# A change to a kernel

A Trainium2 kernel in raw Bass. Each change is traced through the code before it is run; then its result is given, and at the end why.

## The inputs

From the reference program:

~~~python
D_MODEL = 2048
BATCH = 1
SEQ = 256
DEPTH = 1
DEC_BATCH = 8
DEC_SEQ = 4
PAST_LEN = 2048
PAGE_SIZE = 128
N_HEADS = 16
HEAD_DIM = 64
ATTN_WIDTH = N_HEADS * HEAD_DIM
POOL_WIDTH = D_MODEL - ATTN_WIDTH
IN_WIDTH = 3 * ATTN_WIDTH + POOL_WIDTH
POOL_WINDOWS = (2, 4, 8, 16)
N_POOL_GROUPS = len(POOL_WINDOWS)
POOL_GROUP_WIDTH = POOL_WIDTH // N_POOL_GROUPS
POOL_BUF = max(POOL_WINDOWS) - 1
DILATED = ((128, 1), (512, 4), (2048, 16))
MAX_WINDOW = max(w for w, _ in DILATED)
QBLOCK = 128
NUM_BUCKETS = 32
MAX_DISTANCE = MAX_WINDOW
N_GROUPS = 4
EXPERTS_PER_GROUP = 4
N_EXPERTS = N_GROUPS * EXPERTS_PER_GROUP
TOP_K_INNER = 2
D_EXPERT = 512
EPS = 1e-6
SCALE = HEAD_DIM ** -0.5
NEG_INF = -1e30
kernel_name = 'hymba_pool_dilated_hmoe_step'
_drawn_inputs = setup_inputs
def setup_inputs(seed: int = 0) -> dict:
    key = jax.random.key(seed)
    ks = jax.random.split(key, 24)
    win_buf = min(MAX_WINDOW, PAST_LEN)
    nrm = jax.random.normal
    def w(k, shape, fan_in):
        return nrm(k, shape, jnp.float32) * fan_in ** -0.5
    return {
        'x_prompt': nrm(ks[0], (BATCH, SEQ, D_MODEL), jnp.float32),
        'x_sample': nrm(ks[1], (DEC_BATCH, DEC_SEQ, D_MODEL), jnp.float32),
        'cache_k': nrm(ks[2], (DEPTH, DEC_BATCH, win_buf, N_HEADS, HEAD_DIM), jnp.float32),
        'cache_v': nrm(ks[3], (DEPTH, DEC_BATCH, win_buf, N_HEADS, HEAD_DIM), jnp.float32),
        'state_pool': nrm(ks[4], (DEPTH, DEC_BATCH, POOL_BUF, POOL_WIDTH), jnp.float32),
        'rel_bias': 0.5 * nrm(ks[5], (NUM_BUCKETS, N_HEADS), jnp.float32),
        'ln1_w': 1.0 + 0.1 * nrm(ks[6], (DEPTH, D_MODEL), jnp.float32),
        'w_in': w(ks[7], (DEPTH, D_MODEL, IN_WIDTH), D_MODEL),
        'q_norm_w': 1.0 + 0.1 * nrm(ks[8], (DEPTH, HEAD_DIM), jnp.float32),
        'k_norm_w': 1.0 + 0.1 * nrm(ks[9], (DEPTH, HEAD_DIM), jnp.float32),
        'w_pool': w(ks[10], (DEPTH, N_POOL_GROUPS, POOL_GROUP_WIDTH, POOL_GROUP_WIDTH), POOL_GROUP_WIDTH),
        'pool_scale': 1.0 + 0.1 * nrm(ks[11], (DEPTH, POOL_WIDTH), jnp.float32),
        'w_o': w(ks[12], (DEPTH, D_MODEL, D_MODEL), D_MODEL),
        'ln2_w': 1.0 + 0.1 * nrm(ks[13], (DEPTH, D_MODEL), jnp.float32),
        'w_router_group': w(ks[14], (DEPTH, D_MODEL, N_GROUPS), D_MODEL),
        'b_router_group': 0.01 * nrm(ks[15], (DEPTH, N_GROUPS), jnp.float32),
        'w_router_expert': w(ks[16], (DEPTH, D_MODEL, N_EXPERTS), D_MODEL),
        'b_router_expert': 0.01 * nrm(ks[17], (DEPTH, N_EXPERTS), jnp.float32),
        'w_gate': w(ks[18], (DEPTH, N_EXPERTS, D_MODEL, D_EXPERT), D_MODEL),
        'w_up': w(ks[19], (DEPTH, N_EXPERTS, D_MODEL, D_EXPERT), D_MODEL),
        'w_down': w(ks[20], (DEPTH, N_EXPERTS, D_EXPERT, D_MODEL), D_EXPERT),
    }
def setup_inputs(seed=0):
    import zlib
    import numpy as np
    out = dict(_drawn_inputs(seed))
    spreads = {}
    factors = {'q_norm_w': 2.925, 'b_router_group': 64.0, 'b_router_expert': 9.675}
    for name, (base, spread) in spreads.items():
        noise = np.random.default_rng([zlib.crc32(name.encode()), seed]).standard_normal(out[name].shape)
        drawn = base * np.exp(spread * noise) if base else spread * noise
        out[name] = __import__('jax').numpy.asarray(drawn.astype(out[name].dtype))
    for name, factor in factors.items():
        out[name] = (out[name] * factor).astype(out[name].dtype)
    return out
~~~

## The kernel

This version passes the check below. Parts that the changes do not touch are left out, as marked.

~~~python
from contextlib import ExitStack
import math
import numpy as np
import concourse.bass as bass
from concourse import mybir
from concourse.alu_op_type import AluOpType as ALU
F32 = mybir.dt.float32
I32 = mybir.dt.int32
BF16 = mybir.dt.bfloat16
ACT = mybir.ActivationFunctionType
AX = mybir.AxisListType
P = 128
D = 2048
DC = D // P
SEQ, DEC_B, DEC_T, PAST = 256, 8, 4, 2048
NS = DEC_B * DEC_T
TOK = SEQ + NS
CHUNKS = [(0, 128), (128, 128), (256, 32)]
# ... lines 19 to 57 left out
def shape_constants():
# ... lines 59 to 74 left out
    for b in range(DEC_B):
# ... lines 76 to 81 left out
    for g, w in enumerate(POOL_W):
# ... lines 83 to 85 left out
        for b in range(DEC_B):
# ... lines 87 to 95 left out
    eye = np.eye(P, dtype=np.float32)
# ... lines 97 to 99 left out
    out["c_eye"] = np.concatenate([eye, eye[::-1], own], axis=1).copy()
# ... lines 101 to 105 left out
    for k, (t0, n) in enumerate(CHUNKS):
        r[:, 5 * P + k] = TOK - t0 - np.arange(P)
        r[:n, 5 * P + 3 + k] = 1.0
        r[:, 5 * P + 6 + k] = TOK + np.arange(P)
    out["c_route"] = r
    return out
class Steps:
    def __init__(self, eng, sem):
        self.eng, self.sem, self.n = eng, sem, 0
# ... lines 115 to 118 left out
    def settle(self):
        self.eng.wait_ge(self.sem, self.n if self.turn is None else self.turn + self.n)
# ... lines 121 to 130 left out
def build(nc, a, o, ctx):
    def sb(name, shape, dt=F32):
        return ctx.enter_context(nc.sbuf_tensor(name, shape, dt))
    def sem(name):
        return ctx.enter_context(nc.semaphore(name))
    ring = sb("ring", [P, SLOTS, SLOT])
    HT = sb("HT", [P, DC * TOK])
    X = sb("X", [P, 3 * D])
    Z = sb("Z", [P, 3 * IN_W])
    eye2 = sb("eye2", [P, 2 * P + 8])
    small = sb("small", [P, 16 + 16 + 128 + 8 + 16 * 20 + 20 + 16])
# ... lines 142 to 145 left out
    ln2R = sb("ln2R", [P, DC])
    gates = sb("gates", [P, (NQ + 4) * GV])
    PS = ctx.enter_context(nc.psum_tensor("PS", [P, 8, TILE], F32))
    KT, QK, zT = aux[:, 0:AW], aux[:, AW:AW + 768], aux[:, 3200:3200 + 2 * TOK]
    SF = aux[:, 1792:3200].rearrange("p (a n) -> p a n", n=P)
    hT = HT[:, :].rearrange("p (c t) -> p c t", t=TOK)
    x_rows = X[:, :].rearrange("p (c d) -> p c d", d=D)
    z = Z[:, :].rearrange("p (c n) -> p c n", n=IN_W)
    eye, flip = eye2[:, 0:P], eye2[:, P:2 * P]
    own4, own32 = eye2[:, 2 * P:2 * P + 4], eye2[:, 2 * P + 4:2 * P + 8]
    ln1T, ln2T = small[:, 0:16], small[:, 16:32]
    qkw = small[:, 32:160].rearrange("p (w d) -> p w d", d=HD)
    pscale = small[:, 160:168]
    wr = small[:, 168:488].rearrange("p (c n) -> p c n", n=20)
    rb = small[:, 488:508]
    relP = small[0:33, 508:524]
    sq_tmp = X[:, 0:2048]
    near_k = X[:, 2048:3072]
    gS = SF[0:H, 0:3, :].rearrange("p a n -> p (a n)")
    k_tile = [v.rearrange("p (s n) -> p s n", n=AW) for v in (ring[:, 4, 0:3 * AW], ring[:, 5, 0:3 * AW], X[:, 3072:6144])]
    q_tile = [ring[:, 4 + n, 3 * AW:4 * AW] for n in range(2)]
    Qall = QK[:, 0:512].rearrange("p (a n) -> p a n", n=64)
    kTn = QK[:, 512:768].rearrange("p (a n) -> p a n", n=NS)
    xT = Z[:, 6144:6144 + DC * TOK].rearrange("p (c t) -> p c t", t=TOK)
    c_keys, relB = Z[64:105, 3 * IN_W - P - KCOLS:3 * IN_W - P], Z[64:105, 3 * IN_W - P:3 * IN_W]
    Pf = SF[:, :, :].rearrange("p a n -> p (a n)")
    near_s = [Z[:, 3584 + 256 * n:3840 + 256 * n] for n in range(2)]
    PTm = X[:, 0:3584].rearrange("p (s b n) -> p s b n", b=DEC_B, n=64)
    PTn = X[:, 3584:4096].rearrange("p (b n) -> p b n", n=64)
    state = X[0:DEC_B * BUF, 4096:5120]
    OS = X[:, 5120:5376]
    qT, kT = X[:, 5376:5632], X[:, 5632:5888]
    PP = Pf[:, 0:768].rearrange("p (b n) -> p b n", b=2)
    PPT = QK[:, :].rearrange("p (b n) -> p b n", b=2)
    v_new = KT[:, :]
    part, fold = zT[:, 0:TILE], aux[:, 3776:3776 + NS]
    dT = [zT[:, :].rearrange("p (b t) -> p b t", b=2), ring[:, 3, 3 * AW:3 * AW + 2 * TOK].rearrange("p (c t) -> p c t", t=TOK)]
    v_tile = [ring[:, 2 * n:2 * n + 2, :].rearrange("p a n -> p (a n)")[:, 0:7 * AW].rearrange(
        "p (s n) -> p s n", n=AW) for n in range(2)]
    T = ring[:, 4, :].rearrange("p (h n) -> p h n", h=H)
    c_one = ring[0:33, 5, 0:384]
    c_pool = ring[:, 5, 0:1792]
    wpool = ring[:, 5, 1792:3840].rearrange("p (g c e) -> p g c e", g=4, c=2)
# ... lines 189 to 195 stand in the diff
    GS = [gates[:, (NQ + 2 + n) * GV:(NQ + 3 + n) * GV] for n in range(2)]
    XG = [X[:, n * D:(n + 1) * D] for n in range(2)]
    HTG = [v.rearrange("p (c t) -> p c t", t=4 * CAP) for v in (HT[:, 0:4096], Z[:, 4096:8192])]
    OUT = [Z[:, 8192 + 2048 * n:10240 + 2048 * n] for n in range(2)]
    SGT = [Z[:, 256 * n:256 * n + 256].rearrange("p (h t) -> p h t", t=P) for n in range(2)]
    SIL, HID = Z[:, 512:1024], Z[:, 1024:1536]
    HIDT = Z[:, 1536:2048].rearrange("p (f t) -> p f t", t=P)
    SR, SG = Z[:, 3200:3456], Z[:, 3456:3712]
    selb = [ranks[:, 2 * P + 12 + 16 * c:2 * P + 28 + 16 * c] for c in range(PASSES)]
    slot_no = route[:, 2 * P + 1:2 * P + 1 + CAP]
    g_scr = nc.dram_tensor("g_scr", (H, 384), F32).ap()
    q_scr = nc.dram_tensor("q_scr", (NS, AW), F32).ap()
    near_scr = nc.dram_tensor("near_scr", (P, 512), F32).ap()
    xT_scr = nc.dram_tensor("xT_scr", (P, DC * TOK), F32).ap()
    x1_scr = nc.dram_tensor("x1_scr", (TOK, D), F32).ap()
    landed = [sem(f"landed{s}") for s in range(SLOTS + 3)]
    x_in = [sem(f"x_in{k}") for k in range(3)]
    eye_in, const_in, state_in, ln2_in = sem("eye_in"), sem("const_in"), sem("state_in"), sem("ln2_in")
    one_in, keys_in, T_in, pool_in = (sem(n) for n in ("one_in", "keys_in", "T_in", "pool_in"))
    g_stored, route_in = sem("g_stored"), sem("route_in")
    x1_stored, x1_last = sem("x1_stored"), sem("x1_last")
    xT_kept, xT_stored, xT_in = sem("xT_kept"), sem("xT_stored"), [sem(f"xT_in{g}") for g in range(4)]
    stored, pstored = sem("stored"), sem("pstored")
    dve_step, act_step = sem("dve_step"), sem("act_step")
    squares, root_in, roots = sem("squares"), sem("root_in"), sem("roots")
    h_turned, h_moved = sem("h_turned"), sem("h_moved")
    rms_ready = sem("rms_ready")
    bias_mm, g_ready = sem("bias_mm"), sem("g_ready")
    proj_done, z_moved, part_moved, fold_ready, fold_done = (
        sem(n) for n in ("proj_done", "z_moved", "part_moved", "fold_ready", "fold_done"))
    normed = sem("normed")
    k_in, q_in = [sem(f"k_in{n}") for n in range(3)], [sem(f"q_in{n}") for n in range(2)]
    q_stored, near_in, k_used, q_zero = sem("q_stored"), sem("near_in"), sem("k_used"), sem("q_zero")
    sTq, sTk, sTq_moved, sTk_moved = (sem(n) for n in ("sTq", "sTk", "sTq_moved", "sTk_moved"))
    near_zero, near_out, near_back = sem("near_zero"), [sem(f"near_out{n}") for n in range(2)], sem("near_back")
    kt_turned, ktn, near_done, near_moved, new_done, new_moved = (
        sem(n) for n in ("kt_turned", "ktn", "near_done", "near_moved", "new_done", "new_moved"))
    scored, sm_in, sm_exp, sm_norm, sm_turned, ptn_moved, ptm_moved = (
        sem(n) for n in ("scored", "sm_in", "sm_exp", "sm_norm", "sm_turned", "ptn_moved", "ptm_moved"))
    v_in = [sem(f"v_in{n}") for n in range(2)]
    vn_in, o_zero, o_done, os_moved, sOT, ot_moved = (
        sem(n) for n in ("vn_in", "o_zero", "o_done", "os_moved", "sOT", "ot_moved"))
    d_done, d_moved, y_done, y_moved = (sem(n) for n in ("d_done", "d_moved", "y_done", "y_moved"))
    pT, qk_moved, pS, s_added, p_negmax, p_exp, p_inv, p_norm = (
        sem(n) for n in ("pT", "qk_moved", "pS", "s_added", "p_negmax", "p_exp", "p_inv", "p_norm"))
# ... lines 241 to 246 stand in the diff
    idx_copied, pool_turn, rows_ready = sem("idx_copied"), sem("pool_turn"), sem("rows_ready")
    targets_ready = sem("targets_ready")
    gathered = [sem(f"gathered{n}") for n in range(2)]
    part_done, part_added, half_out = (sem(n) for n in ("part_done", "part_added", "half_out"))
    piece_in = [sem(f"piece_in{n}") for n in range(3)]
    scattered = [sem(f"scattered{n}") for n in range(2)]
    htg_turned, htg_moved, gs_ready = (sem(n) for n in ("htg_turned", "htg_moved", "gs_ready"))
    sr_ready, sgt_done, sgt_moved, sel_ready, erank_done, combined, out_moved = (
        sem(n) for n in ("sr_ready", "sgt_done", "sgt_moved", "sel_ready", "erank_done", "combined", "out_moved"))
    g0_used, u0_used, d0_used = sem("g0_used"), sem("u0_used"), sem("d0_used")
    gate_done, up_done, sil_ready, hid_ready = sem("gate_done"), sem("up_done"), sem("sil_ready"), sem("hid_ready")
    hidT_done, hidT_moved, down_done, out_rows = sem("hidT_done"), sem("hidT_moved"), sem("down_done"), sem("out_rows")
    w_in_t = a["w_in"][0].rearrange("(c p) n -> p c n", p=P)
    w_o_t = a["w_o"][0].rearrange("(c p) n -> p c n", p=P)
    xp_t = a["x_prompt"][0].rearrange("(c p) d -> p c d", p=P)
    xs_t = a["x_sample"].rearrange("b t d -> (b t) d")
    def load_half(q, w_t, col, par, half):
        s = 2 * par + half
        q.dma_start(ring[:, s, :].rearrange("p (c n) -> p c n", n=TILE),
                    w_t[:, half * 8:half * 8 + 8, col:col + TILE]).then_inc(landed[s], 16)
    def load_columns(q, w_t, col, par):
        for half in range(2):
            load_half(q, w_t, col, par, half)
    def mid_rows(q, name, b, dst, done):
        q.dma_start(dst, a[name][0, b, PAST - 512:PAST - NEAR].rearrange("(s p) h d -> p s (h d)", p=P)).then_inc(done, 16)
    def far_rows(q, name, b, dst, done):
        src = a[name][0, b, 0:PAST - 512].rearrange("(s x j) h d -> x s j (h d)", j=16, x=32)
# ... lines 274 to 303 left out
    def _(sp):
# ... lines 305 to 313 left out
        sp.dma_start(relB[0:32].rearrange("p (b h) -> p b h", h=H),
                     a["small"][0:32, 572:588].unsqueeze(1).to_broadcast([32, DEC_B, H])).then_inc(keys_in, 16)
# ... lines 316 to 331 left out
        for n in range(3, 2 * DEC_B):
# ... lines 333 to 337 left out
        for n in range(2):
            sp.wait_ge(near_out[n], 16 * 4 * DEC_B // 2)
        sp.dma_start(Pf[:, 0:512], near_scr).then_inc(near_back, 16)
        sp.wait_ge(near_moved, DEC_B)
# ... lines 342 to 349 left out
        sp.wait_ge(k_used, 2 * DEC_B - 1)
        sp.dma_start(state, a["state_pool"][0].rearrange("b r n -> (b r) n")).then_inc(state_in, 16)
        sp.wait_ge(k_used, 2 * DEC_B)
# ... lines 353 to 360 left out
        for b in range(2, DEC_B):
            sp.wait_ge(o_done, b - 1)
            values(b)
        sp.wait_ge(o_done, DEC_B - 1)
        load_columns(sp, w_o_t, 0, 0)
        sp.wait_ge(xT_stored, 16 * 4)
        sp.wait_ge(o_done, DEC_B)
        sp.wait_ge(y_done, 8)
        for g in range(4):
            c0, c1 = 4 * g * TOK, 4 * (g + 1) * TOK
            sp.dma_start(X[:, c0:c1], xT_scr[:, c0:c1]).then_inc(xT_in[g], 16)
        load_columns(sp, w_o_t, TILE, 1)
        sp.wait_ge(pO, PAIRS)
        sp.wait_ge(sOT, DEC_B)
# ... lines 375 to 380 left out
        def experts(it, par8):
# ... lines 382 to 408 left out
            for k in range(4):
                for j in range(12):
# ... lines 411 to 414 left out
                    elif i == 2:
                        sp.wait_ge(o_done, DEC_B)
# ... lines 417 to 439 left out
        most = sp.value_load(pidx[0:1, 52:53], min_val=0, max_val=2 * TOK)
# ... lines 441 to 446 left out
    def _(pool):
# ... lines 448 to 450 left out
        for r in range(4):
            for q in range(DC // RUN):
                pool.dma_start(ln2R[32 * r:32 * r + 32, RUN * q:RUN * q + RUN].unsqueeze(2),
                               a["small"][:, 16 + 4 * q + r:17 + 4 * q + r].rearrange("(p c) n -> p c n", c=RUN),
                               allow_slow_non_contiguous=True).then_inc(ln2_in, 16)
        for b in range(DEC_B):
# ... lines 457 to 471 left out
        for b in range(DEC_B):
# ... lines 473 to 479 left out
        def gather(n, at=None):
            at = 53 + 2 * n if at is None else at
            pool.indirect_dma_start(
                out=XG[n], out_offset=None, in_=x1_scr,
                in_offset=bass.IndirectOffsetOnAxis(ap=pidx[:, at:at + 1], axis=0),
                bounds_check=TOK - 1, oob_is_err=False,
            ).then_inc(gathered[n], 16)
        def scatter_columns(half):
            to = bass.IndirectOffsetOnAxis(ap=pidx[:, 57:58], axis=0)
            return pool.indirect_dma_start(out=o["y"].rearrange("t (h d) -> (t h) d", h=2), out_offset=to,
                                           in_=XG[1][:, half * D // 2:(half + 1) * D // 2], in_offset=None,
                                           element_offset=half * D // 2, bounds_check=2 * TOK - 1, oob_is_err=False)
        def scatter(n, added):
            to = bass.IndirectOffsetOnAxis(ap=pidx[:, 54 + 2 * n:55 + 2 * n], axis=0)
            if added:
                return pool.indirect_dma_start(out=o["y"], out_offset=to, in_=XG[n], in_offset=None,
                                               compute_op=ALU.add, bounds_check=TOK - 1, oob_is_err=False)
            return pool.indirect_dma_start(out=o["y"], out_offset=to, in_=XG[n], in_offset=None,
                                           bounds_check=TOK - 1, oob_is_err=False)
# ... lines 499 to 520 left out
        pool.wait_ge(pstored, 16 * (1 + DEC_B))
# ... lines 522 to 524 left out
        pool.dma_start(x1_scr[SEQ:TOK, D - P:D], z[0:NS, 2, D - P:D]).then_inc(x1_last, 16)
# ... lines 526 to 534 left out
        most = pool.value_load(pidx[0:1, 52:53], min_val=0, max_val=2 * TOK)
# ... lines 536 to 558 left out
    def _(act):
        act.dma_start(eye2[:, :], a["c_eye"]).then_inc(eye_in, 16)
        act.dma_start(small[:, 0:508], a["small"][:, 0:508]).then_inc(const_in, 16)
        act.dma_start(small[:, 508:524], a["small"][:, 572:588]).then_inc(const_in, 16)
# ... lines 563 to 571 left out
        for n in range(12):
            g, (t0, m) = n % 4, CHUNKS[ORDER[n // 4]]
# ... lines 574 to 576 left out
            act.activation(xT[:, 4 * g:4 * g + 4, t0:t0 + m],
                           PS[:, TURN_BANKS[n % 4], 0:4 * m].rearrange("p (c t) -> p c t", c=4),
                           ACT.Copy).then_inc(xT_kept, 1)
# ... lines 580 to 582 left out
        act.activation(gS, PS[0:H, 5, 0:384], ACT.Copy).then_inc(g_ready, 1)
# ... lines 584 to 595 left out
        def near_turned(b):
            for g in range(2):
                act.wait_ge(kt_turned, 2 * b + g + 1)
                act.activation(KT[:, g * TILE:(g + 1) * TILE], PS[:, 6 + g, :], ACT.Copy).then_inc(ktn, 1)
            if b + 1 < DEC_B:
                near_rows(act, "cache_k", b + 1, near_k, near_in)
        def near_scores(b):
# ... lines 603 to 605 left out
            act.activation(near_s[b % 2], PS[:, 5, 0:256], ACT.Copy).then_inc(near_moved, 1)
        act.sem_inc(z_moved, 3)
        act.wait_ge(rms_ready, 1)
        for g in range(32):
            nb, r = g // 4, g % 4
            if r == 1:
                if nb == 7:
                    for n in range(2):
                        act.wait_ge(near_out[n], 16 * 4 * DEC_B // 2)
                chunk_out(nb, 0, 0, proj_done, 3 * nb + 1)
                act.wait_ge(proj_done, 3 * nb + 2)
                act.activation(part, PS[:, 2, :], ACT.Copy).then_inc(part_moved, 1)
# ... lines 618 to 623 left out
            if g == 0:
                act.wait_ge(xT_kept, 12)
                for n in range(4):
                    act.dma_start(xT_scr[:, 4 * n * TOK:4 * (n + 1) * TOK].rearrange("p (c t) -> p c t", t=TOK),
# ... lines 628 to 630 left out
            if g == 10:
                act.wait_ge(sTq, 1)
                act.wait_ge(q_zero, 1)
                for e in range(2):
                    r = slice(64 * e, 64 * e + 64)
                    act.activation(Qall[r].rearrange("p a (b e t) -> p (a b) e t", e=2, t=4)[:, :, e, :],
                                   PS[r, 6, 0:256].rearrange("p (x t) -> p x t", t=4), ACT.Copy).then_inc(sTq_moved, 1)
# ... lines 638 to 643 left out
            if g == 21:
# ... lines 645 to 647 left out
                act.activation(stat[:, 112:113], eye[:, 0:1], ACT.Exp).then_inc(tables_in, 1)
            if g == 25:
                act.wait_ge(sTk, 1)
                act.activation(kTn, PS[:, 5, 256:512].rearrange("p (a t) -> p a t", t=NS), ACT.Copy).then_inc(sTk_moved, 1)
            if g == 27:
                act.wait_ge(new_done, 1)
                act.activation(SF[:, 7, :].rearrange("p (b a e) -> p b a e", a=PAIRS, e=2),
                               PS[:, 5, 128:256].rearrange("p (a b e) -> p b a e", b=DEC_B, e=2),
                               ACT.Copy).then_inc(new_moved, 1)
# ... lines 657 to 661 left out
        act.activation(PTn.rearrange("p b (h t) -> p t b h", t=4),
                       PS[:, 5, :].rearrange("p (t b h) -> p t b h", t=4, h=H), ACT.Copy).then_inc(ptn_moved, 1)
        def heads_turned(i):
            act.wait_ge(pT, i + 1)
            act.activation(qT, PS[:, 6, 0:256], ACT.Copy, scale=SCALE).then_inc(qk_moved, 1)
            act.activation(kT, PS[:, 6, 256:512], ACT.Copy).then_inc(qk_moved, 1)
        def pool_out(k):
            act.wait_ge(y_done, k + 1)
            act.activation(hT[:, 8 + k, :], PS[:, 7, 0:TOK], ACT.Identity, scale=pscale[:, k:k + 1]).then_inc(y_moved, 1)
        heads_turned(0)
        for i in range(PAIRS):
# ... lines 673 to 675 left out
            act.activation(dT[i // 2 % 2][:, i % 2, :], PS[:, 7, 0:TOK], ACT.Copy).then_inc(d_moved, 1)
            act.wait_ge(p_negmax, i + 1)
            for par in range(2):
                for q, (c0, c1) in enumerate(((0, 128), (128, 384))):
                    n = 2 * par + q
                    act.activation(PP[:, par, c0:c1], PP[:, par, c0:c1], ACT.Exp, bias=stat[:, 68 + n:69 + n],
                                   accum_out=stat[:, 76 + n:77 + n]).then_inc(p_exp, 1)
            if i + 1 < PAIRS:
                heads_turned(i + 1)
            act.wait_ge(o_done, i + 1)
            act.wait_ge(sOT, i)
            act.activation(OS, PS[:, 4, 0:256], ACT.Copy).then_inc(os_moved, 1)
            act.wait_ge(pPT, i + 1)
            act.activation(PPT, PS[:, 0:2, 0:384], ACT.Copy).then_inc(ppt_moved, 1)
            if i >= 2:
                pool_out(i - 2)
            act.wait_ge(pO, i + 1)
            act.activation(hT[:, i, 0:SEQ], PS[:, 4, 256:512], ACT.Copy).then_inc(po_moved, 1)
        for k in range(6, 8):
            pool_out(k)
        act.wait_ge(root_in, 7)
        act.activation(stat[:, 113:114], eye[:, 0:1], ACT.Sqrt).then_inc(tables_in, 1)
        for t in range(5):
            c0, c1 = (t * TILE, min(t * TILE + TILE, D - P)) if t < 4 else (D - P, D)
            for k, (t0, m) in enumerate(CHUNKS):
                act.wait_ge(rows_moved, 3 * t + k + 1 if t < 4 else (13, 13, 14)[k])
                act.activation(z[0:m, k, D + c0:D + c1], z[0:m, k, c0:c1], ACT.Square,
                               accum_out=stat[0:m, 140 + 5 * k + t:141 + 5 * k + t]).then_inc(squares, 1)
            if t < 4:
                act.dma_start(x1_scr[0:SEQ, c0:c1].rearrange("(c p) d -> p c d", p=P),
# ... lines 706 to 712 stand in the diff
            act.wait_ge(exp_in, n + 1)
            v = R[:, 60:72] if n == 0 else R[:, 132:135]
            act.activation(v, v, ACT.Exp).then_inc(expd, 1)
        def prepared(n, nth):
            act.wait_ge(sgt_done, nth)
            act.activation(SGT[n], PS[:, 7, 0:256].rearrange("p (h t) -> p h t", t=P), ACT.Copy).then_inc(sgt_moved, 1)
        def experts(it, last=False):
            for k in range(4):
                if k % 2 and not (last and k == 3):
                    prepared(1 - k // 2, it * 2 + (k // 2 + 2))
                act.wait_ge(gate_done, it * 4 + (k + 1))
                act.activation(SIL, PS[:, 0, :], ACT.Silu).then_inc(sil_ready, 1)
                act.wait_ge(hidT_done, it * 4 + (k + 1))
                act.activation(HIDT, PS[:, 2, :].rearrange("p (f t) -> p f t", t=P), ACT.Copy).then_inc(hidT_moved, 1)
                for q in range(4):
                    if q < 3:
                        act.wait_ge(down_part, it * 12 + (3 * k + q + 1))
                    else:
                        act.wait_ge(down_done, it * 4 + (k + 2))
                    act.activation(OUT[k % 2][:, q * TILE:(q + 1) * TILE], PS[:, 3 + q, :], ACT.Copy).then_inc(out_moved, 1)
        act.wait_ge(x1_stored, 16 * 8)
        act.wait_ge(x1_last, 32)
        prepared(0, 1)
        experts(0)
        experts(1, last=True)
        act.wait_ge(idx_ready, 1)
        most = act.value_load(pidx[0:1, 52:53], min_val=0, max_val=2 * TOK)
# ... lines 740 to 745 left out
    def _(pe):
        def mm(out, lhsT, rhs, start, stop):
            return pe.matmul(out, lhsT, rhs, start=start, stop=stop, skip_group_check=True)
# ... lines 749 to 751 left out
        def turn_x(n):
# ... lines 753 to 758 left out
            for q in range(4):
                c = 4 * g + q
                ins = pe.transpose(PS[:, TURN_BANKS[n % 4], q * m:(q + 1) * m], x_rows[0:m, k, c * P:(c + 1) * P],
                                   eye[0:m, 0:m])
# ... lines 763 to 766 left out
        def column_part(n, r):
            halves = [ring[:, 2 * (n % 2) + h, :].rearrange("p (c n) -> p c n", n=TILE) for h in range(2)]
            def tokens(k, bank, half):
                t0, m = CHUNKS[k]
                for c in range(8):
                    cc = half * 8 + c
                    ins = mm(PS[0:m, bank, :], hT[:, cc, t0:t0 + m], halves[half][:, c, :], cc == 0, cc == DC - 1)
# ... lines 774 to 779 left out
            elif r == 1:
# ... lines 781 to 787 left out
                for cc in range(DC):
                    j = 32 * (cc % 4)
                    ins = mm(PS[j:j + NS, 2, :], hT[:, cc, SEQ:TOK], halves[cc // 8][:, cc % 8, :],
                             cc < 4, cc >= DC - 4)
                ins.then_inc(proj_done, 1)
            elif r == 2:
# ... lines 794 to 799 left out
                mm(PS[0:NS, 3, :], fold, part, True, True).then_inc(fold_done, 1)
            else:
                tokens(1, 1, 1).then_inc(proj_done, 1)
        def turn_queries():
            pe.wait_ge(normed, 1)
            for pair in range(PAIRS):
                ins = pe.transpose(PS[:, 6, pair * NS:(pair + 1) * NS], z[0:NS, 2, pair * P:(pair + 1) * P],
                                   eye[0:NS, 0:NS])
            ins.then_inc(sTq, 1)
        def turn_near(b):
# ... lines 810 to 814 left out
            for pair in range(PAIRS):
                ins = pe.transpose(PS[:, 6 + pair // 4, (pair % 4) * P:(pair % 4 + 1) * P],
                                   near_k[:, pair * P:(pair + 1) * P], eye)
                if pair % 4 == 3:
                    ins.then_inc(kt_turned, 1)
        def near_products(b):
# ... lines 821 to 825 left out
            if b == DEC_B - 1:
                pe.wait_ge(sTk_moved, 1)
            for half in range(2):
                for j in range(4):
                    pair = 4 * half + j
                    ins = mm(PS[32 * j:32 * j + 8, 5, half * P:(half + 1) * P], Qall[:, pair, b * 8:b * 8 + 8],
                             KT[:, pair * P:(pair + 1) * P], True, True)
            ins.then_inc(near_done, 1)
        def turn_new_keys():
            pe.wait_ge(normed, 3)
            pe.wait_ge(near_moved, DEC_B - 1)
            for pair in range(PAIRS):
                ins = pe.transpose(PS[:, 5, 256 + pair * NS:256 + (pair + 1) * NS],
                                   z[0:NS, 2, AW + pair * P:AW + (pair + 1) * P], eye[0:NS, 0:NS])
            ins.then_inc(sTk, 1)
        def new_products():
            pe.wait_ge(near_moved, DEC_B)
            for pair in range(PAIRS):
                for t in range(4):
                    ins = mm(PS[32 * t:32 * t + 32, 5, 128 + pair * H:128 + (pair + 1) * H], kTn[:, pair, :],
                             Qall[:, pair, :].rearrange("p (x t) -> p x t", t=4)[:, :, t], True, True)
            ins.then_inc(new_done, 1)
        def all_scores():
            pe.wait_ge(keys_in, 48)
            pe.wait_ge(near_moved, DEC_B)
            pe.wait_ge(new_moved, 1)
            pe.wait_ge(k_used, 2 * DEC_B)
            for n in range(3):
                s0, s1 = 4 * n, min(4 * n + 4, NKEY)
                ins = mm(PS[:, 5 + n, 0:(s1 - s0) * P], relB, c_keys[:, s0 * P:s1 * P], True, n == 0)
                for s in range(s0, s1) if n else ():
                    ins = mm(PS[:, 5 + n, (s - s0) * P:(s - s0 + 1) * P], SF[:, s, :], eye, False, True)
                ins.then_inc(scored, 1)
        def turn_probs():
            pe.wait_ge(sm_norm, 4)
            for s in range(NKEY):
                ins = pe.transpose(PS[:, 5 + s // 4, (s % 4) * P:(s % 4 + 1) * P], SF[:, s, :], eye)
                if s % 4 == 3 or s == NKEY - 1:
                    ins.then_inc(sm_turned, 1)
        for g in range(32):
            column_part(g // 4, g % 4)
            if g == 0:
# ... lines 868 to 871 left out
                mm(PS[0:H, 5, 0:384], relP, c_one, True, True).then_inc(bias_mm, 1)
# ... lines 873 to 886 left out
        def turn_heads(i):
            if i:
                pe.wait_ge(qk_moved, 2 * i)
            for c in range(2):
                mm(PS[:, 6, c * P:(c + 1) * P], z[:, c, i * P:(i + 1) * P], flip, True, True)
            for c in range(2):
                ins = pe.transpose(PS[:, 6, (2 + c) * P:(3 + c) * P], z[:, c, AW + i * P:AW + (i + 1) * P], eye)
            ins.then_inc(pT, 1)
        def head_scores(i):
# ... lines 896 to 898 left out
            for c, (k0, k1) in enumerate(((0, 128), (128, 384))):
                for par in range(2):
                    r = slice(64 * par, 64 * par + 64)
                    ins = mm(PS[:, 2 + par, k0:k1], qT[r, c * P:(c + 1) * P], kT[r, 0:k1 - k0], True, True)
            ins.then_inc(pS, 1)
        def windows(i):
# ... lines 905 to 911 left out
            mm(bank[:, 0:256], z[:, 0, u0:u0 + P], c_pool[:, g * 256:(g + 1) * 256], True, False)
            mm(bank[:, 128:256], z[:, 1, u0:u0 + P], c_pool[:, 1024 + g * 128:1152 + g * 128], False, True)
            mm(bank[:, 256:288], state[:, g * GW + ch * P:g * GW + (ch + 1) * P],
               c_pool[0:DEC_B * BUF, 1536 + g * 32:1568 + g * 32], False, False)
            mm(bank[:, 256:288], z[0:NS, 2, u0:u0 + P],
               c_pool[0:NS, 1664 + g * 32:1696 + g * 32], False, True).then_inc(d_done, 1)
        def group_map(k):
# ... lines 919 to 922 left out
            for ch in range(2):
                ins = mm(PS[:, 7, 0:TOK], wpool[:, g, ch, eh * P:(eh + 1) * P], dT[g % 2][:, ch, :], ch == 0, ch == 1)
            ins.then_inc(y_done, 1)
        def outputs(b, slots):
            for s in slots:
                probs = PTn[:, b, :] if s == 6 else v_probs(s, b)
                values = v_new if s == 7 else v_tile[b % 2][:, s, :]
                for j in range(4):
                    ins = mm(PS[32 * j:32 * j + H, 4, 0:256], probs[:, j * H:(j + 1) * H],
# ... lines 932 to 941 left out
        for i in range(PAIRS):
# ... lines 943 to 959 left out
            for par in range(2):
                for n in range(3):
                    ins = mm(PS[:, par, n * P:(n + 1) * P], PP[:, par, n * P:(n + 1) * P], flip, True, True)
            ins.then_inc(pPT, 1)
            if i >= 2:
                group_map(i - 2)
            pe.wait_ge(os_moved, i + 1)
            if i:
                pe.wait_ge(ot_moved, i)
            for half in range(2):
                ins = pe.transpose(PS[:, 5, half * P:(half + 1) * P], OS[:, half * P:(half + 1) * P], eye)
            ins.then_inc(sOT, 1)
            pe.wait_ge(ppt_moved, i + 1)
            for par in range(2):
                v0 = 2 * AW + i * P + 64 * par
                mm(PS[64 * par:64 * par + 64, 4, 256:512], z[:, 0, v0:v0 + 64], PPT[:, par, 0:256], True, False)
                ins = mm(PS[64 * par:64 * par + 64, 4, 384:512], z[:, 1, v0:v0 + 64], PPT[:, par, 256:384], False, True)
            ins.then_inc(pO, 1)
        for k in range(6, 8):
            group_map(k)
        pe.wait_ge(po_moved, PAIRS)
        pe.wait_ge(y_moved, 8)
        pe.wait_ge(ot_moved, DEC_B)
        def turn_column(c):
            pe.wait_ge(x1T_done, c + 1)
            if c % 4 == 0 and c:
                pe.wait_ge(rows_moved, 3 * (c // 4))
            for k, (t0, m) in enumerate(CHUNKS):
# ... lines 988 to 995 stand in the diff
            if n >= 2:
                pe.wait_ge(x1T_done, n - 1)
            for half in range(2):
                s = 2 * (n // 4 % 2) + half
                if n % 4 == 0:
                    pe.wait_ge(landed[s], 16 * (n // 8) + 16 * (BASE_WO[s] + 1))
                w = ring[:, s, :].rearrange("p (c n) -> p c n", n=TILE)
                for c in range(8):
                    cc = half * 8 + c
                    ins = mm(PS[:, n % 2, 0:TOK], w[:, c, (n % 4) * P:(n % 4 + 1) * P], hT[:, cc, :],
# ... lines 1006 to 1018 stand in the diff
        pe.wait_ge(oh_ready, 2)
        for n, parts in enumerate((((tri, 0),), ((ones, 0), (tri, 1)), ((ones, 0), (ones, 1), (tri, 2)),
                                   ((ones, 0), (ones, 1), (ones, 2)))):
            for q, (m, k) in enumerate(parts):
                ins = mm(PS[:, 7, 4 * n:4 * n + 4], m, oh[k], q == 0, q == len(parts) - 1)
        ins.then_inc(rank_done, 1)
        def pass_table(c, bank, at, col0, n_col):
            for k in range(3):
                ins = mm(PS[:, bank, at + n_col * c:at + n_col * (c + 1)], Pm[:, c, k, :],
                         R[:, col0 + n_col * k:col0 + n_col * (k + 1)], k == 0, k == 2)
            ins.then_inc(idx_done, 1)
        def expert_ranks(c, ready):
            pe.wait_ge(sel_ready, ready)
            ins = mm(PS[:, 3, 128 + 16 * c:144 + 16 * c], tri, selb[c], True, True)
            if c == 0:
                ins = mm(PS[:, 3, 176:192], ones, selb[c], True, True)
            ins.then_inc(erank_done, 1)
        pe.wait_ge(pm_ready, 3)
        pass_table(0, 6, 64, 292, 12)
        pe.wait_ge(sel_ready, 1)
        pass_table(0, 3, 64, 364, 16)
        expert_ranks(0, 2)
        def select(n, j, bank):
            for i in range(2):
                c = 2 * j + i
                q0 = c // RUN * RUN * P
                ins = mm(PS[:, bank, 256 * i:256 * i + 256], XG[n][:, q0 + c % RUN:q0 + RUN * P:RUN], SR, True, True)
            ins.then_inc(htg_turned, 1)
        def turn_gates():
            for h in range(2):
                ins = pe.transpose(PS[:, 7, h * P:(h + 1) * P], SG[:, h * P:(h + 1) * P], eye)
# ... lines 1050 to 1059 left out
        def experts(it, first=False, last=False):
            def up(k, bank, w_half, done):
# ... lines 1062 to 1069 left out
                for c in range(8):
# ... lines 1071 to 1074 left out
                    for e in range(2):
                        col = (2 * (k % 2) + e) * CAP
                        ins = mm(PS[64 * e:64 * e + 64, bank, :], HTG[k // 2][:, cc, col:col + CAP], w[e][:, c, :],
                                 cc == 0, cc == DC - 1)
                ins.then_inc(done, 1)
            def turn_hidden(k):
                pe.wait_ge(hid_ready, it * 4 + (k + 1))
                for f in range(4):
                    ins = pe.transpose(PS[:, 2, f * P:(f + 1) * P], HID[:, f * P:(f + 1) * P], eye)
                ins.then_inc(hidT_done, 1)
            def down(k, half):
# ... lines 1086 to 1093 left out
                for g in range(8):
                    f, q = (g % 2, g // 2) if half else (g // 4, g % 4)
                    ff = half * 2 + f
                    for e in range(2):
                        ins = mm(PS[64 * e:64 * e + 64, 3 + q, :], HIDT[:, ff, 64 * e:64 * e + 64],
# ... lines 1099 to 1102 left out
            def down_columns(half, piece):
# ... lines 1104 to 1114 left out
                for qq in range(2):
                    q = 2 * half + qq
                    for f in range(2 * piece, 2 * piece + 2):
                        for e in range(2):
                            ins = mm(PS[64 * e:64 * e + 64, 3 + q, :], HIDT[:, f, 64 * e:64 * e + 64],
# ... lines 1120 to 1132 left out
            def combine(n):
                pe.wait_ge(sgt_moved, it * 2 + (n + 1))
                for q in range(4):
# ... lines 1136 to 1140 left out
                    for h in range(2):
                        ins = mm(PS[:, 7 if q % 2 else 2, :], SGT[n][:, h, :], OUT[h][:, q * TILE:(q + 1) * TILE],
                                 h == 0, h == 1)
                    ins.then_inc(combined, 1)
            def combine_early(q):
# ... lines 1146 to 1152 left out
                mm(PS[:, 7 if q % 2 else 2, :], SGT[1][:, 0, :], OUT[0][:, q * TILE:(q + 1) * TILE],
                   True, True).then_inc(part_done, 1)
            def combine_late(q):
# ... lines 1156 to 1158 left out
                mm(PS[:, LAST_BANKS[q], :], SGT[1][:, 1, :], OUT[1][:, q * TILE:(q + 1) * TILE],
# ... lines 1160 to 1225 left out
        most = pe.value_load(pidx[0:1, 52:53], min_val=0, max_val=2 * TOK)
# ... lines 1227 to 1246 left out
    def _(dve):
        steps = Steps(dve, dve_step)
        did, settle = steps.did, steps.settle
        dve.memset(stat[:, 0:4], 1.0).then_inc(root_in, 1)
        dve.wait_ge(const_in, 32)
        for n in range(12):
            k, g = ORDER[n // 4], n % 4
            t0, m = CHUNKS[k]
            dve.wait_ge(h_turned, n + 1)
            dve.tensor_tensor(hT[:, 4 * g:4 * g + 4, t0:t0 + m],
# ... lines 1257 to 1260 left out
        dve.tensor_scalar(stat[:, 4:7], stat[:, 0:3], 1.0 / D, EPS, ALU.mult, ALU.add).then_inc(root_in, 1)
# ... lines 1262 to 1264 left out
        dve.tensor_reduce(fold, eye.rearrange("p (j t) -> p t j", t=NS), AX.X, ALU.add).then_inc(fold_ready, 1)
# ... lines 1266 to 1269 left out
        def head_squares(w, part):
# ... lines 1271 to 1276 left out
            settle()
            did(dve.tensor_reduce(sums, tmp.rearrange("p (s d) -> p s d", d=HD), AX.X, ALU.add))
            settle()
            dve.tensor_scalar(sums, sums, 1.0 / HD, EPS, ALU.mult, ALU.add).then_inc(root_in, 1)
        def head_norm(w, part):
# ... lines 1282 to 1288 left out
            settle()
            if w == 0 and part == 0:
                did(dve.tensor_scalar(sums, sums, SCALE, None, ALU.mult))
                settle()
            did(dve.tensor_tensor(v4, v4, sums.rearrange("p (c h) -> p c h", h=H).unsqueeze(3).to_broadcast(
                [m, nk, H, HD]), ALU.mult))
            settle()
            dve.tensor_tensor(v4, v4, wide, ALU.mult).then_inc(normed, 1)
        def step(ins):
            did(ins)
            settle()
        def scores(n):
# ... lines 1301 to 1306 left out
            dve.tensor_reduce(SF[:, s0:s0 + SLOT3, b * H:(b + 1) * H], tile.rearrange("p s (h d) -> p s h d", d=HD),
                              AX.X, ALU.add).then_inc(k_used, 1)
# ... lines 1309 to 1313 left out
        for n in range(2 * DEC_B):
# ... lines 1315 to 1334 left out
        step(dve.tensor_tensor(Pf[:, near], S3[:, near], Pf[:, near], ALU.add))
        for n in range(4):
            did(dve.tensor_reduce(part4[:, :, n], by_step(S3 if n else Pf, n), AX.X, ALU.max))
        settle()
        step(dve.tensor_reduce(most4, part4, AX.X, ALU.max))
# ... lines 1340 to 1342 left out
        for n in range(4):
            did(dve.tensor_reduce(part4[:, :, n], by_step(Pf, n), AX.X, ALU.add))
        settle()
        step(dve.tensor_reduce(most4, part4, AX.X, ALU.add))
# ... lines 1347 to 1354 left out
        dve.wait_ge(z_moved, 3 + 24)
        dve.memset(PS[:, 4, 0:256], 0.0).then_inc(o_zero, 1)
        dve.wait_ge(T_in, 16)
        for i in range(PAIRS):
            dve.wait_ge(pS, i + 1)
            for c0, c1, t0 in ((0, 128, 128), (128, 384, 0)):
                dve.tensor_tensor(PP[:, :, c0:c1], PS[:, 2:4, c0:c1], T[:, 2 * i:2 * i + 2, t0:t0 + c1 - c0],
                                  ALU.add).then_inc(s_added, 1)
            dve.wait_ge(s_added, 2 * i + 2)
            for q, (c0, c1) in enumerate(((0, 128), (128, 384))):
                did(dve.tensor_reduce(stat[:, 84 + q:87 + q:2], PP[:, :, c0:c1], AX.X, ALU.max))
            settle()
            dve.tensor_scalar(stat[:, 68:72], stat[:, 84:88], -1.0, None, ALU.mult).then_inc(p_negmax, 1)
            dve.wait_ge(p_exp, 4 * i + 4)
            dve.reciprocal(stat[:, 88:92], stat[:, 76:80]).then_inc(p_inv, 1)
            dve.wait_ge(p_inv, i + 1)
            for q, (c0, c1) in enumerate(((0, 128), (128, 384))):
                dve.tensor_tensor(PP[:, :, c0:c1], PP[:, :, c0:c1],
                                  stat[:, 88 + q:91 + q:2].unsqueeze(2).to_broadcast([P, 2, c1 - c0]),
                                  ALU.mult).then_inc(p_norm, 1)
            dve.wait_ge(sOT, i + 1)
            for e in range(2):
                r = slice(64 * e, 64 * e + 64)
                blocks = PS[r, 5, 4 * e:4 * e + 272].rearrange("p (c x) -> p c x", x=136)[:, :, 0:128].rearrange(
                    "p c (s y) -> p s c y", y=32)[:, :, :, 0:4]
                ins = dve.tensor_copy(hT[r, 0:PAIRS, SEQ + 4 * i:SEQ + 4 * i + 4].rearrange(
                    "p (s c) t -> p s c t", c=2), blocks)
# ... lines 1382 to 1387 stand in the diff
        did(dve.memset(R, 0.0))
        did(dve.memset(pidx[:, 2 * NQ + 2:2 * NQ + 4], TOK))
        did(dve.memset(GT, 0.0))
        def rows_turned(t):
            n = TILE if t < 3 else TILE - P
            dve.wait_ge(x1_turned, 4 * t + n // P)
            for k, (t0, m) in enumerate(CHUNKS):
                dve.tensor_copy(z[0:m, k, t * TILE:t * TILE + n], PS[0:m, 2 + k, 0:n]).then_inc(rows_moved, 1)
        def column_added(c):
            dve.wait_ge(wo_done, c + 1)
            if c % 4 == 0:
                dve.wait_ge(xT_in[c // 4], 16)
            dve.tensor_tensor(x1T[:, c, :], PS[:, c % 2, 0:TOK], x1T[:, c, :], ALU.add).then_inc(x1T_done, 1)
        dve.wait_ge(stored, 16 * 5)
        dve.wait_ge(pstored, 16 * 9)
        for c in range(DC):
            if c == 3:
                dve.wait_ge(route_in, 16)
                did(dve.tensor_copy(ranks[:, 0:2 * P], route[:, 0:2 * P]))
            if c in (4, 8, 12, 15):
                rows_turned((c - 1) // 4)
            column_added(c)
        dve.wait_ge(x1_turned, DC)
        dve.tensor_copy(z[:, 0:2, D - P:D], PS[:, 6, 0:2 * P].rearrange("p (c n) -> p c n", n=P)).then_inc(rows_moved, 1)
        dve.tensor_copy(z[0:NS, 2, D - P:D], PS[0:NS, 6, 2 * P:3 * P]).then_inc(rows_moved, 1)
        dve.wait_ge(squares, 3 + 15)
        did(dve.tensor_reduce(stat[:, 0:3], stat[:, 140:155].rearrange("p (k t) -> p k t", t=5), AX.X, ALU.add))
        settle()
        dve.tensor_scalar(stat[:, 4:7], stat[:, 0:3], 1.0 / D, EPS, ALU.mult, ALU.add).then_inc(root_in, 1)
# ... lines 1417 to 1422 left out
        for k, (t0, m) in enumerate(CHUNKS):
            did(dve.scalar_tensor_tensor(L[0:m, k, :], PS[0:m, 6, 20 * k:20 * k + 20], stat[0:m, 8 + k:9 + k],
                                         rb[0:m], ALU.mult, ALU.add))
        settle()
# ... lines 1427 to 1445 left out
        def first_of(dst, src, most, best, g):
            step(dve.tensor_tensor(dst, src, each(most, g), ALU.is_equal))
            step(dve.tensor_tensor(dst, dst, order.to_broadcast([P, 3, g, 4]), ALU.mult))
            step(dve.tensor_reduce(best, dst, AX.X, ALU.max))
            step(dve.tensor_tensor(dst, dst, each(best, g), ALU.is_equal))
        step(dve.tensor_reduce(m5, L5, AX.X, ALU.max))
# ... lines 1452 to 1464 left out
        did(dve.tensor_reduce(R[:, 224:225], PS[:, 7, 12:16], AX.X, ALU.max))
        step(dve.tensor_reduce(pos, rank, AX.X, ALU.add))
# ... lines 1467 to 1473 left out
        def rows_of(c):
# ... lines 1475 to 1478 left out
            dve.tensor_scalar(at, both(of[:, 0:4]), -1.0, 1.0 * TOK, ALU.mult, ALU.add).then_inc(rows_ready, 1)
            step(dve.tensor_copy(got, of))
            did(dve.tensor_copy(GT[:, 8 * c:8 * c + 8, 4].rearrange("p (h g) -> p h g", g=4), both(got[:, 8:12])))
            if c == 0:
                did(dve.tensor_scalar(pidx[:, 57:58], got[:, 3:4], -2.0, 2.0 * TOK, ALU.mult, ALU.add))
            dve.tensor_scalar(to, both(got[:, 0:4]), -1.0, 1.0 * TOK, ALU.mult, ALU.add).then_inc(targets_ready, 1)
        def chosen_of(c):
            dve.tensor_copy(selb[c], PS[:, 3, 64 + 16 * c:80 + 16 * c]).then_inc(sel_ready, 1)
        def ranks_of(c):
            ahead = GT[:, 8 * c:8 * c + 4, 5:9]
            step(dve.scalar_tensor_tensor(ahead, PS[:, 3, 128 + 16 * c:144 + 16 * c].rearrange("p (g v) -> p g v", v=4),
                                          1.0, selb[c].rearrange("p (g v) -> p g v", v=4), ALU.add, ALU.mult))
            did(dve.tensor_scalar(GT[:, 8 * c + 4:8 * c + 8, 5:9], ahead, -1.0 * CAP, None, ALU.add))
        def gates_of(c):
# ... lines 1493 to 1495 left out
            settle()
        slots(0)
        le4 = L5[:, :, 1:5, :]
        step(dve.scalar_tensor_tensor(work, top, NEG, le4, ALU.mult, ALU.add))
        step(dve.tensor_reduce(m4, work, AX.X, ALU.max))
        first_of(second, work, m4, d4, NG)
        rs = R[:, 364:412].rearrange("p (k g v) -> p k g v", g=NG, v=4)
        step(dve.tensor_tensor(rs, top, second, ALU.add))
# ... lines 1504 to 1508 left out
        dve.tensor_reduce(ge.rearrange("p k n -> p (k n)"), d4, AX.X, ALU.add).then_inc(exp_in, 1)
# ... lines 1510 to 1513 left out
        did(dve.tensor_reduce(R[:, 225:226], PS[:, 3, 176:192], AX.X, ALU.max))
        settle()
# ... lines 1516 to 1526 left out
        step(dve.tensor_reduce(g1.rearrange("p k n -> p (k n)"), expg, AX.X, ALU.add))
        step(dve.tensor_scalar(tmp3, ge, 1.0, None, ALU.add))
# ... lines 1529 to 1536 left out
        step(dve.tensor_tensor(rg, rg, work, ALU.add))
# ... lines 1538 to 1546 left out
        settle()
# ... lines 1548 to 1555 left out
        def experts(it, added=False, last=False):
# ... lines 1557 to 1572 left out
            def rows_out(n):
                for q in range(4):
# ... lines 1575 to 1579 left out
                    else:
                        dve.tensor_tensor(v, PS[:, bank, :], v, ALU.add).then_inc(out_rows, 1)
            for n in range(2):
                hidden(2 * n)
                places(n)
                if last and n:
                    for q in range(4):
                        dve.wait_ge(part_done, q + 1)
                        v = XG[1][:, q * TILE:(q + 1) * TILE]
                        dve.tensor_tensor(v, PS[:, 7 if q % 2 else 2, :], v, ALU.add).then_inc(part_added, 1)
# ... lines 1590 to 1599 left out
        most = dve.value_load(pidx[0:1, 52:53], min_val=0, max_val=2 * TOK)
        with dve.If(most > P):
# ... lines 1602 to 1612 left out
            settle()
# ... lines 1614 to 1620 left out
_OUTS = [("y", (TOK + P, D)), ("k_prompt", (1, 1, SEQ, H, HD)), ("v_prompt", (1, 1, SEQ, H, HD)),
         ("pool_prompt", (1, 1, BUF, PW)), ("k_sample", (1, DEC_B, DEC_T, H, HD)),
         ("v_sample", (1, DEC_B, DEC_T, H, HD)), ("pool_sample", (1, DEC_B, BUF, PW))]
def small_inputs(i):
    s = np.zeros((P, 588), np.float32)
    s[:, 0:16] = i["ln1_w"][0].reshape(DC, P).T
    s[:, 16:32] = i["ln2_w"][0].reshape(DC, P).T
# ... lines 1628 to 1630 left out
    s[:, 168:488].reshape(P, DC, 20)[:, :, 0:4] = i["w_router_group"][0].reshape(DC, P, 4).transpose(1, 0, 2)
    s[:, 168:488].reshape(P, DC, 20)[:, :, 4:20] = i["w_router_expert"][0].reshape(DC, P, 16).transpose(1, 0, 2)
# ... lines 1633 to 1640 left out
def kernel(**inputs):
# ... lines 1642 to 1648 left out
    given["small"] = small_inputs(inputs)
# ... lines 1650 to 1659 left out
    return (y[0:SEQ].reshape(1, SEQ, D), y[SEQ:TOK].reshape(DEC_B, DEC_T, D),
            r["out_k_prompt"], r["out_v_prompt"], r["out_pool_prompt"],
            r["out_k_sample"], r["out_v_sample"], r["out_pool_sample"])
~~~

## The check

Each version is built for the chip and then run in the instruction-level simulator with its race detector on. The run must end, and the outputs must be finite and agree with the reference within bounds. A version can fail by a data race, a semaphore race, a deadlock, NaN or inf, wrong values, a read of memory that it has not written, or a refusal by the build. The simulator fills memory that was never written with NaN and refuses most reads of bytes that still belong to an earlier tile.

## Change 1, to the kernel above

~~~diff
--- before.py
+++ after.py
@@ -189,7 +189,8 @@
     x1T = X[:, 0:DC * TOK].rearrange("p (c t) -> p c t", t=TOK)
     route = X[:, 4608:4608 + 653]
     R = X[:, 5264:5264 + 460]
-    LG = X[0:20, 5728:5728 + TOK]
+    LG = X[:, 5728:5728 + TOK]
+    fold20 = small[:, 32:52]
     R2 = X[:, 6016:6144]
     Pm = Z[:, 2048:3200].rearrange("p (c k n) -> p c k n", c=3, k=3)
     GT = gates[:, 0:(NQ + 2) * GV].rearrange("p (n v) -> p n v", v=GV)
@@ -241,6 +242,7 @@
     pPT, ppt_moved, pO, po_moved = (sem(n) for n in ("pPT", "ppt_moved", "pO", "po_moved"))
     tables_in, down_part = sem("tables_in"), sem("down_part")
     wo_done, x1T_done, x1_turned, rows_moved = (sem(n) for n in ("wo_done", "x1T_done", "x1_turned", "rows_moved"))
+    router_zero = sem("router_zero")
     rl_done, rl_moved, lgT_done, expd = sem("rl_done"), sem("rl_moved"), sem("lgT_done"), sem("expd")
     exp_in, oh_ready, rank_done, pm_ready, idx_done, idx_ready, gates_ready = (
         sem(n) for n in ("exp_in", "oh_ready", "rank_done", "pm_ready", "idx_done", "idx_ready", "gates_ready"))
@@ -706,7 +708,7 @@
                               z[:, 0:2, c0:c1]).then_inc(x1_stored, 16)
                 act.dma_start(x1_scr[SEQ:TOK, c0:c1], z[0:NS, 2, c0:c1]).then_inc(x1_stored, 16)
         act.wait_ge(rl_done, 1)
-        act.activation(LG, PS[0:20, 5, 0:TOK], ACT.Copy).then_inc(rl_moved, 1)
+        act.activation(LG, PS[:, 5, 0:TOK], ACT.Copy).then_inc(rl_moved, 1)
         act.wait_ge(root_in, 8)
         act.activation(stat[:, 4:7], stat[:, 4:7], ACT.Sqrt).then_inc(roots, 1)
         for n in range(2):
@@ -988,8 +990,13 @@
                 bank, at = (2 + k, c % 4 * P) if c < DC - 1 else (6, k * P)
                 ins = pe.transpose(PS[0:m, bank, at:at + P], x1T[:, c, t0:t0 + m], eye)
             ins.then_inc(x1_turned, 1)
-        def router_block(c):
-            ins = mm(PS[0:20, 5, 0:TOK], wr[:, c, :], x1T[:, c, :], c == 0, c == DC - 1)
+        def router_blocks(c):
+            if c % 4 != 3:
+                return
+            if c == 3:
+                pe.wait_ge(router_zero, 1)
+            for j in range(4):
+                ins = mm(PS[32 * j:32 * j + 20, 5, 0:TOK], wr[:, c - 3 + j, :], x1T[:, c - 3 + j, :], c == 3, c == DC - 1)
             if c == DC - 1:
                 ins.then_inc(rl_done, 1)
         for n in range(DC):
@@ -1006,13 +1013,14 @@
                              cc == 0, cc == DC - 1)
                 if half == 0 and n:
                     turn_column(n - 1)
-                    router_block(n - 1)
+                    router_blocks(n - 1)
             ins.then_inc(wo_done, 1)
         turn_column(DC - 1)
-        router_block(DC - 1)
+        router_blocks(DC - 1)
         pe.wait_ge(rl_moved, 1)
+        pe.wait_ge(router_zero, 2)
         for k, (t0, m) in enumerate(CHUNKS):
-            ins = pe.transpose(PS[0:m, 6, k * 20:(k + 1) * 20], LG[:, t0:t0 + m], eye[0:20, 0:20])
+            ins = mm(PS[0:m, 6, k * 20:(k + 1) * 20], LG[:, t0:t0 + m], fold20, True, True)
         ins.then_inc(lgT_done, 1)
         tri, ones = ranks[:, 0:P], ranks[:, P:2 * P]
         oh = [ranks[:, 2 * P + 4 * k:2 * P + 4 * k + 4] for k in range(3)]
@@ -1382,6 +1390,8 @@
                 if e == 0:
                     did(ins)
             ins.then_inc(ot_moved, 1)
+        dve.memset(PS[:, 5, 0:TOK], 0.0).then_inc(router_zero, 1)
+        dve.tensor_reduce(fold20, eye.rearrange("p (j t) -> p t j", t=32)[:, 0:20, :], AX.X, ALU.add).then_inc(router_zero, 1)
         dve.memset(stat[:, 140:155], 1.0).then_inc(root_in, 1)
         did(dve.tensor_tensor(wr, wr, ln2T.unsqueeze(2).to_broadcast([P, DC, 20]), ALU.mult))
         dve.wait_ge(pO, PAIRS)
~~~

### Trace

1. The hunks in order.
- Views: `LG` grows from `X[0:20, 5728:6016]` to all 128 partitions; `fold20 = small[:, 32:52]` is new.
- Semaphores: `router_zero` is new.
- ACT: the copy to `LG` now reads `PS[:, 5, 0:288]` on all partitions.
- PE `router_blocks`: blocks run in fours at c = 3, 7, 11, 15, into partitions `32*j:32*j+20` of bank 5, after `router_zero` >= 1.
- PE tail: the calls are renamed; a wait for `router_zero` >= 2 is added; three transposes become matmuls of `LG[:, t0:t0+m]` with `fold20` into bank 6.
- DVE: after the pair loop, a memset of `PS[:, 5, 0:TOK]` and a reduce into `fold20`, each adding 1 to `router_zero`.

2. Bytes of `LG`. TOK is 288, so the columns are 5728 to 6015. `x1T` covers 0 to 4607, `route` 4608 to 5260, `R` 5264 to 5723, `R2` 6016 to 6143. Does the growth to partitions 20 to 127 hit a live view? `kT = X[:, 5632:5888]` overlaps it. PE reads `kT` in `head_scores`, before `pO` and before any router block; ACT writes `LG` after `act.wait_ge(rl_done, 1)`, which PE raises at c = 15. `k_tile[2]`, columns 3072 to 6143, belongs to the key phase, long before. `XG` ends at column 4095. No printed view collides.

3. Bytes of `fold20`. Columns 32 to 51 lie inside `qkw = small[:, 32:160]`. Are the norm weights still wanted? Their visible consumer is `head_norm` on DVE (`wide`; its definition is left out), and its last use comes before the pair loop. That loop needs `z_moved` and the scores, and then passes eight rounds of `p_exp` and `sOT`. The write is on the same in-order queue. `pscale` starts at 160 and `wr` at 168, both outside. The DMA into `small` ended at `const_in` 32.

4. Contents of `fold20`. `eye.rearrange("p (j t) -> p t j", t=32)` is [128, 32, 4]; the slice is [128, 20, 4]; the reduce over j leaves [128, 20], the shape of `small[:, 32:52]`. Element (p, t) sums eye[p, 32j + t] over j = 0..3: 1 when p mod 32 = t, else 0. Partition 0 selects column 0, partition 51 (32 + 19) column 19, and partition 20 selects nothing. All is fp32, with one SBUF input.

5. The router loop. `router_blocks(n-1)` runs for n = 1..15, thus c = 0..14, and once for c = 15.
- c = 0, 1, 2: returns.
- c = 3: waits, then j = 0..3 read columns 0, 1, 2, 3 with start True, into partitions 0, 32, 64, 96.
- c = 7: columns 4 to 7, start False, added. c = 11 does the same with 8 to 11.
- c = 15: columns 12 to 15, stop True, then `rl_done`.
All 16 columns are used once. `turn_column(c)` runs first with `pe.wait_ge(x1T_done, c + 1)`, so columns c-3 to c are present. `wr` is scaled on DVE before `column_added(0)`, so it is no later than before. Nothing shown overwrites `x1T` between a column's addition and its later read; the gathers into `XG` follow from routing results.

6. Start flags. Does the start of j = 1 destroy j = 0's partial sum? The Trainium skill's PSUM page says `first_mm` clears written bits over the bank times the quadrants that the matmul writes. Each j has its own quadrant, so four groups stay open independently. At c = 7 the bits in columns 0 to 287 of each quadrant are set and the product is added. Twenty output partitions starting at 0, 32, 64 and 96 are legal column tiles. Contraction is over all 128 rows each time, so these are not different row tiles.

7. The idle rows 20 to 31 of each quadrant. ACT now reads them, and `fold20` multiplies them by 0, so a NaN there would poison everything. A matmul of 20 columns leaves their data untouched, and the memset covers all 128 partitions of the same 288 columns. Those rows are therefore zero at the ACT read. The memset is ordered before the first matmul by `router_zero` >= 1, and before ACT through PE's `rl_done`.

8. Does the memset race in bank 5? Its former users are the `OS` transposes and the DVE copies from `PS[r, 5, ...]`. For i = 7 DVE waited `sOT` 8, the last PE write of the attention phase there. The copies that read it precede the memset on the same engine; VectorE is strict FIFO, and its next operation waits for the pipe to empty, so this write follows those reads. It is a write after a read, not the stale-read case for which a semaphore is required. ACT's printed reads at this stage use banks 0, 1, 4, 6 and 7. PE then writes banks 0 and 1 for `w_o`, 2, 3, 4 and 6 for turns, and first touches 5 at c = 3, behind the wait.

9. The counts of `router_zero`. Could the reduce meet the wait for 1? Both increments come from DVE, in order, and the first is attached to the memset. Value 1 means that the memset completed; value 2 adds the reduce. Neither depends on a router result, and both stand before the `pO` wait, so no cycle forms. `root_in` keeps its own sequence.

10. The fold. For chunk k, `lhsT` is [128, m], `rhs` [128, 20], output [m, 20] at bank 6, columns 20k. It sums the four quadrants' partial logits, the same layout as before. `LG` is ready through `rl_moved`. Bank 6 still held column 15's turned rows: does DVE finish reading them? ACT's t = 4 loop waits `rows_moved` 13, 13, 14 before it reaches the `LG` copy, and 12 + 2 = 14 covers both DVE copies. So `rl_moved` also closes that bank. Each start clears bits only, and none of these outputs accumulates across chunks.

11. Values. The sum of 16 blocks is regrouped as four sums of four, then combined with exact ones in fp32. Only rounding changes; an expert choice could flip only at a nearly exact tie.

12. Weighing. No fault was found. The riskiest new access is ACT's read of rows 20 to 31 of each quadrant in bank 5, closed by `dve.memset(PS[:, 5, 0:TOK], 0.0)` with `pe.wait_ge(router_zero, 1)`. What remains open is a consumer of `small[:, 32:52]` or of the wider `LG` bytes in unprinted lines, and the detector's treatment of the memset directly behind the copies. The forecast is a pass.

Verdict before the run: it passes the check (chance of passing: 88 in 100).

### Result

The version failed with a data race.

~~~text
RaceCondition: Single-core race (core 0)
WRITE(PS) without proper synchronization with prior op READ(PS) which is DVE instruction #178, but this WRITE is only synchronized with DVE instructions through #177.
Prior Instruction I-5629 : DVE TensorCopy wait:S[sOT]>=8 out=[dt.float32@HT_set+284:[[4608, 64], [288, 8], [1, 4]]] in=[dt.float32@PS_set+2560:[[4096, 64], [32, 4], [136, 2], [1, 4]]]  update:S[dve_step]++1
Current Instruction I-5631 : DVE Memset out=[dt.float32@PS_set+2560:[[4096, 128], [1, 288]]] mode=Const constant=0  update:S[router_zero]++1
~~~

## Trying a fix

The message sets a WRITE, DVE Memset I-5631 with `router_zero`++1, against a prior READ, DVE TensorCopy I-5629, numbered #178, waiting `sOT` >= 8 and adding 1 to `dve_step`. That read is the `e == 0` copy of i = 7 from bank 5, offset 2560. DVE knows its own work only through #177. The added `dve.memset(PS[:, 5, 0:TOK], 0.0)` follows both copies with no wait; step 8 relied on engine order. The `e == 1` copy, which adds to `ot_moved`, is equally open. A repair must wait for both copies before the memset: `settle()` covers the `dve_step` copy, and `ot_moved` >= DEC_B the other. The memset must keep following the last use of bank 5, so the waits belong directly before it. The reduce over `qkw` has no such recent reader.

~~~diff
--- before.py
+++ after.py
@@ -1391,4 +1391,6 @@
                     did(ins)
             ins.then_inc(ot_moved, 1)
+        settle()
+        dve.wait_ge(ot_moved, DEC_B)
         dve.memset(PS[:, 5, 0:TOK], 0.0).then_inc(router_zero, 1)
         dve.tensor_reduce(fold20, eye.rearrange("p (j t) -> p t j", t=32)[:, 0:20, :], AX.X, ALU.add).then_inc(router_zero, 1)
~~~

Both reading copies are now complete before the memset is issued. `ot_moved` gains one in each of the eight rounds, so DEC_B is reachable, and `settle()` counts increments already issued on the same queue; no cycle forms and no count changes. The remaining risk is a hidden second fault: a left-out user of the wider `LG` bytes or of `small[:, 32:52]`, or of bank 5. The printed lines show none, so a pass is likely. Chance of passing: 88 in 100.

The patched version passed the check.

The run confirms that the two waits clear the reported race and that the change then passes whole. They ran together, so neither is proven necessary alone; nothing was run on a chip. The patch cures the fault in the checker's terms. "The reduce over `qkw` has no such recent reader" partly rests on left-out lines, among them the definition of `wide`.

## Why change 1 failed

The deciding rule comes from the message: program order on DVE does not count as synchronization of a write with an earlier read by the same engine.

Before the change, the first rewrite of bank 5 after these copies came from PE, behind `pe.wait_ge(ot_moved, DEC_B)`. The new memset comes ahead of that wait and is not covered by it.

Harm on a chip is unclear. The Trainium skill's VectorE page measures a stale same-engine read-after-write and says that an instruction that is not held starts early, but the measurement does not concern a write after a read.

The trace in hindsight. Step 8 went wrong. It found the exact pair, then closed it with "VectorE is strict FIFO, and its next operation waits for the pipe to empty, so this write follows those reads", and exempted a write after a read from needing a semaphore. That turned issue order into completion order.

The VectorE page qualifies the sentence used: an instruction that is not held starts earlier. By its model this memset is not held: it has no input, the preceding copy has no pointer scalar, and the last printed DVE output into PSUM, the memset of bank 4, also starts in quadrant 0. By the same model the `e == 1` copy is held, because it reads PSUM from partition 64 after a copy that reads from partition 0, so I-5629 has finished before it starts; on a chip only the `e == 1` copy could still be running when the memset starts. The patched version waits for both.

The code gave a hint: elsewhere DVE waits on its own semaphores, as in `dve.wait_ge(s_added, 2 * i + 2)`, though there before it reads what it wrote. Step 12 left the detector's treatment of this pair open yet forecast a pass. Step 3 also named the in-order queue for `qkw`, which alone would not be enough. Its conclusion holds for the printed reader through the pair loop: the message counts DVE's work through #177 as covered, and `head_norm` runs before that loop.

To carry over. When a change makes an engine overwrite what it has itself just read, as when the first rewrite of a PSUM bank moves from PE to DVE, look for a wait that shows those reads complete before the new write: on their own increments, or on one that is raised only after them. Queue order on VectorE does not satisfy the checker, and a wait that PE performs does not cover a DVE instruction unless DVE in turn waits, directly or through another engine, for something that PE raises after it.
